# Startup load order, split input load and early shift products, with the window-mask matmuls regrouped

A Trainium2 kernel in raw Bass, reviewed for correctness before it was run.

## The reference

~~~python
import math
import jax
import jax.numpy as jnp
from jax import lax
import numpy as np
D_MODEL = 1024
BATCH = 1
SEQ = 256
DEPTH = 2
GRID_W = 64
CTX_LEN = 256
QBLK = 128
EPS = 1e-6
NEG_INF = -1e30
ROPE_DIM = 64
ROPE_BASE = 10000.0
N_MOD = 9
FFN_DIM = 2816
FFN_RES = 0.5
N_BRANCH = 3
DIFF_D = 64
DIFF_HEADS = D_MODEL // (2 * DIFF_D)
DIFF_V = 2 * DIFF_D
WIN_HEAD_DIM = 64
WIN_Q_HEADS = D_MODEL // WIN_HEAD_DIM
WIN_KV_HEADS = WIN_Q_HEADS // 4
WIN_GROUP = WIN_Q_HEADS // WIN_KV_HEADS
WINDOW = 128
WIN_SCALE = WIN_HEAD_DIM ** -0.5
MLA_HEADS = D_MODEL // 128
MLA_Q_RANK = 384
MLA_KV_RANK = 256
MLA_NOPE = 128
MLA_ROPE = ROPE_DIM
MLA_V = 128
MLA_SCALE = (MLA_NOPE + MLA_ROPE) ** -0.5
MIX_SPLITS = (
    DIFF_HEADS * 2 * DIFF_D,
    DIFF_HEADS * 2 * DIFF_D,
    DIFF_HEADS * DIFF_V,
    WIN_Q_HEADS * WIN_HEAD_DIM,
    WIN_KV_HEADS * WIN_HEAD_DIM,
    WIN_KV_HEADS * WIN_HEAD_DIM,
    MLA_Q_RANK,
    MLA_KV_RANK,
    MLA_ROPE,
    N_BRANCH * D_MODEL,
)
MIX_IN = sum(MIX_SPLITS)
MIX_CUTS = tuple(int(v) for v in np.cumsum(MIX_SPLITS)[:-1])
kernel_name = 'hybrid_diffusion_parallel_branch_block'
def rms_norm(x, g):
    xf = x.astype(jnp.float32)
    y = xf * lax.rsqrt(jnp.mean(xf * xf, axis=-1, keepdims=True) + EPS)
    return (y * g.astype(jnp.float32)).astype(x.dtype)
def modulate(x, shift, scale):
    return x * (1 + scale) + shift
def swiglu(x, w_in, w_out):
    a, b = jnp.split(x @ w_in, 2, axis=-1)
    return (jax.nn.silu(a) * b) @ w_out
def ffn_sublayer(t, shift, scale, gate, g_pre, g_post, w_in, w_out):
    y = swiglu(modulate(rms_norm(t, g_pre), shift, scale), w_in, w_out)
    return t + FFN_RES * gate * rms_norm(y, g_post)
def axial_rope_tables(n):
    rows = n // GRID_W
    row = jnp.repeat(jnp.arange(rows), GRID_W).astype(jnp.float32)
    col = jnp.tile(jnp.arange(GRID_W), rows).astype(jnp.float32)
    quarter = ROPE_DIM // 4
    inv_freq = 1.0 / (ROPE_BASE ** (jnp.arange(quarter, dtype=jnp.float32) / quarter))
    ang_r = row[:, None] * inv_freq
    ang_c = col[:, None] * inv_freq
    return (jnp.cos(ang_r), jnp.sin(ang_r), jnp.cos(ang_c), jnp.sin(ang_c))
def apply_rope2d(x, tabs):
    cr, sr, cc, sc = (t.reshape((1, t.shape[0]) + (1,) * (x.ndim - 3) + (t.shape[1],)) for t in tabs)
    xf = x.astype(jnp.float32)
    r1, r2, c1, c2 = jnp.split(xf, 4, axis=-1)
    out = jnp.concatenate([r1 * cr - r2 * sr, r2 * cr + r1 * sr,
                           c1 * cc - c2 * sc, c2 * cc + c1 * sc], axis=-1)
    return out.astype(x.dtype)
def maybe_rope(t, tabs):
    return t if tabs is None else apply_rope2d(t, tabs)
def project(hm, w_in):
    return jnp.split(hm @ w_in, MIX_CUTS, axis=-1)
def mixer_kv(parts, kv_norm_g, w_ukv, tabs):
    B, N = parts[0].shape[:2]
    a_k = maybe_rope(parts[1].reshape(B, N, DIFF_HEADS, 2, DIFF_D), tabs)
    a_v = parts[2].reshape(B, N, DIFF_HEADS, DIFF_V)
    b_k = maybe_rope(parts[4].reshape(B, N, WIN_KV_HEADS, WIN_HEAD_DIM), tabs)
    b_v = parts[5].reshape(B, N, WIN_KV_HEADS, WIN_HEAD_DIM)
    kv = (rms_norm(parts[7], kv_norm_g) @ w_ukv).reshape(B, N, MLA_HEADS, MLA_NOPE + MLA_V)
    c_kr = maybe_rope(parts[8], tabs)
    return (a_k, a_v, b_k, b_v, kv[..., :MLA_NOPE], c_kr, kv[..., MLA_NOPE:])
def mixer_q(parts, q_norm_g, w_uq, tabs):
    B, N = parts[0].shape[:2]
    a_q = maybe_rope(parts[0].reshape(B, N, DIFF_HEADS, 2, DIFF_D), tabs)
    b_q = maybe_rope(parts[3].reshape(B, N, WIN_KV_HEADS, WIN_GROUP, WIN_HEAD_DIM), tabs)
    q = (rms_norm(parts[6], q_norm_g) @ w_uq).reshape(B, N, MLA_HEADS, MLA_NOPE + MLA_ROPE)
    return (a_q, b_q, q[..., :MLA_NOPE], maybe_rope(q[..., MLA_NOPE:], tabs))
def diff_attend(q, k, v, lam):
    s = jnp.einsum('bqhnd,bkhnd->bhnqk', q, k, preferred_element_type=jnp.float32) / math.sqrt(DIFF_D)
    p = jax.nn.softmax(s, axis=-1)
    a = p[:, :, 0] - lam * p[:, :, 1]
    return jnp.einsum('bhqk,bkhe->bqhe', a.astype(v.dtype), v)
def sink_attend(q, segments, sink):
    B, Q = q.shape[:2]
    scores = []
    for k, v, mask in segments:
        s = jnp.einsum('bqhgd,bkhd->bhgqk', q, k, preferred_element_type=jnp.float32) * WIN_SCALE
        scores.append(s if mask is None else jnp.where(mask, s, NEG_INF))
    sink_col = jnp.broadcast_to(sink.astype(jnp.float32).reshape(1, WIN_KV_HEADS, WIN_GROUP, 1, 1),
                                (B, WIN_KV_HEADS, WIN_GROUP, Q, 1))
    p = jax.nn.softmax(jnp.concatenate(scores + [sink_col], axis=-1), axis=-1)
    outs = []
    start = 0
    for k, v, _ in segments:
        n = k.shape[1]
        outs.append(jnp.einsum('bhgqk,bkhd->bqhgd', p[..., start:start + n].astype(v.dtype), v))
        start += n
    return sum(outs[1:], outs[0])
def mla_attend(q_nope, q_rope, k_nope, k_rope, v):
    s = (jnp.einsum('bqhd,bkhd->bhqk', q_nope, k_nope, preferred_element_type=jnp.float32)
         + jnp.einsum('bqhr,bkr->bhqk', q_rope, k_rope, preferred_element_type=jnp.float32)) * MLA_SCALE
    p = jax.nn.softmax(s, axis=-1)
    return jnp.einsum('bhqk,bkhd->bqhd', p.astype(v.dtype), v)
def sweep_query_blocks(attend, qs, extra=()):
    S = qs[0].shape[1]
    nblk = S // QBLK
    blocks = tuple(jnp.moveaxis(q.reshape((q.shape[0], nblk, QBLK) + q.shape[2:]), 1, 0) for q in qs)
    out = lax.map(lambda xs: attend(*xs), blocks + tuple(extra))
    out = jnp.moveaxis(out, 0, 1)
    return out.reshape((out.shape[0], S) + out.shape[3:])
def band_blocks(t):
    B, S = t.shape[:2]
    nblk = S // QBLK
    tp = jnp.pad(t, [(0, 0), (QBLK, QBLK)] + [(0, 0)] * (t.ndim - 2))
    tp = tp.reshape((B, nblk + 2, QBLK) + t.shape[2:])
    band = jnp.concatenate([tp[:, :-2], tp[:, 1:-1], tp[:, 2:]], axis=2)
    return jnp.moveaxis(band, 1, 0)
def mix_latent(q, kv_lat, kv_ctx, lam, sink, band_mask, key_valid):
    a_q, b_q, c_qn, c_qr = q
    a_k, a_v, b_k, b_v, c_kn, c_kr, c_v = kv_lat
    ca_k, ca_v, cb_k, cb_v, cc_kn, cc_kr, cc_v = kv_ctx
    cat = lambda u, w: jnp.concatenate([u, w], axis=1)
    ka, va = cat(a_k, ca_k), cat(a_v, ca_v)
    ya = sweep_query_blocks(lambda qb: diff_attend(qb, ka, va, lam), (a_q,))
    yb = sweep_query_blocks(
        lambda qb, kb, vb, kvd: sink_attend(qb, ((kb, vb, band_mask & kvd[None, :]), (cb_k, cb_v, None)), sink),
        (b_q,), (band_blocks(b_k), band_blocks(b_v), key_valid))
    kn, kr, vc = cat(c_kn, cc_kn), cat(c_kr, cc_kr), cat(c_v, cc_v)
    yc = sweep_query_blocks(lambda qn, qr: mla_attend(qn, qr, kn, kr, vc), (c_qn, c_qr))
    return ya, yb, yc
def mix_context(q, kv_ctx, lam, sink):
    a_q, b_q, c_qn, c_qr = q
    a_k, a_v, b_k, b_v, c_kn, c_kr, c_v = kv_ctx
    ya = diff_attend(a_q, a_k, a_v, lam)
    yb = sink_attend(b_q, ((b_k, b_v, None),), sink)
    yc = mla_attend(c_qn, c_qr, c_kn, c_kr, c_v)
    return ya, yb, yc
def merge_branches(ya, yb, yc, gates, subln_g, lambda_init, branch_w, w_out):
    B, N = ya.shape[:2]
    ya = (rms_norm(ya, subln_g) * (1.0 - lambda_init)).reshape(B, N, DIFF_HEADS * DIFF_V)
    yb = yb.reshape(B, N, WIN_Q_HEADS * WIN_HEAD_DIM)
    yc = yc.reshape(B, N, MLA_HEADS * MLA_V)
    ga, gb, gc = jnp.split(jax.nn.sigmoid(gates), N_BRANCH, axis=-1)
    merged = ga * (ya @ branch_w[0]) + gb * (yb @ branch_w[1]) + gc * (yc @ branch_w[2])
    return merged @ w_out
def setup_inputs(seed: int = 0) -> dict:
    key = jax.random.key(seed)
    ks = jax.random.split(key, 19)
    nrm = lambda k, shape, scale: scale * jax.random.normal(k, shape, jnp.float32)
    return {
        'x': nrm(ks[0], (BATCH, SEQ, D_MODEL), 1.0),
        'c': nrm(ks[1], (BATCH, D_MODEL), 1.0),
        'ctx': nrm(ks[2], (BATCH, CTX_LEN, D_MODEL), 1.0),
        'c_ctx': nrm(ks[3], (D_MODEL,), 1.0),
        'ada_w': nrm(ks[4], (DEPTH, D_MODEL, N_MOD * D_MODEL), 0.3 * D_MODEL ** -0.5),
        'ada_b': nrm(ks[5], (DEPTH, N_MOD * D_MODEL), 0.02),
        'norm_g': 1.0 + nrm(ks[6], (DEPTH, 6, D_MODEL), 0.02),
        'ffn_w_in': nrm(ks[7], (DEPTH, 2, D_MODEL, 2 * FFN_DIM), D_MODEL ** -0.5),
        'ffn_w_out': nrm(ks[8], (DEPTH, 2, FFN_DIM, D_MODEL), FFN_DIM ** -0.5),
        'mix_w_in': nrm(ks[9], (DEPTH, D_MODEL, MIX_IN), D_MODEL ** -0.5),
        'diff_lambda': nrm(ks[10], (DEPTH, 4, DIFF_D), 0.1),
        'diff_subln_g': 1.0 + nrm(ks[11], (DEPTH, DIFF_V), 0.02),
        'win_sink': nrm(ks[12], (DEPTH, WIN_Q_HEADS), 0.5),
        'mla_q_norm_g': 1.0 + nrm(ks[13], (DEPTH, MLA_Q_RANK), 0.02),
        'mla_kv_norm_g': 1.0 + nrm(ks[14], (DEPTH, MLA_KV_RANK), 0.02),
        'mla_w_uq': nrm(ks[15], (DEPTH, MLA_Q_RANK, MLA_HEADS * (MLA_NOPE + MLA_ROPE)), MLA_Q_RANK ** -0.5),
        'mla_w_ukv': nrm(ks[16], (DEPTH, MLA_KV_RANK, MLA_HEADS * (MLA_NOPE + MLA_V)), MLA_KV_RANK ** -0.5),
        'branch_w': nrm(ks[17], (DEPTH, N_BRANCH, D_MODEL, D_MODEL), D_MODEL ** -0.5),
        'mix_w_out': nrm(ks[18], (DEPTH, D_MODEL, D_MODEL), D_MODEL ** -0.5),
    }
def reference(x, c, ctx, c_ctx, ada_w, ada_b, norm_g, ffn_w_in, ffn_w_out, mix_w_in,
              diff_lambda, diff_subln_g, win_sink, mla_q_norm_g, mla_kv_norm_g,
              mla_w_uq, mla_w_ukv, branch_w, mix_w_out):
    B, S, _ = x.shape
    tabs = axial_rope_tables(S)
    nblk = S // QBLK
    qq = jnp.arange(QBLK)[:, None]
    kk = jnp.arange(3 * QBLK)[None, :]
    band_mask = jnp.abs(kk - QBLK - qq) <= WINDOW
    kpos = jnp.arange(nblk)[:, None] * QBLK - QBLK + kk
    key_valid = (kpos >= 0) & (kpos < S)
    silu_c = jax.nn.silu(c)[:, None, :]
    silu_cc = jax.nn.silu(c_ctx)
    h = ctx
    for l in range(DEPTH):
        last = l == DEPTH - 1
        lambda_init = 0.8 - 0.6 * math.exp(-0.3 * l)
        mx = jnp.split(silu_c @ ada_w[l] + ada_b[l], N_MOD, axis=-1)
        mc = jnp.split(silu_cc @ ada_w[l] + ada_b[l], N_MOD, axis=-1)
        g = norm_g[l]
        dl = diff_lambda[l].astype(jnp.float32)
        lam = jnp.exp(jnp.sum(dl[0] * dl[1])) - jnp.exp(jnp.sum(dl[2] * dl[3])) + lambda_init
        x = ffn_sublayer(x, mx[0], mx[1], mx[2], g[0], g[1], ffn_w_in[l, 0], ffn_w_out[l, 0])
        h = ffn_sublayer(h, mc[0], mc[1], mc[2], g[0], g[1], ffn_w_in[l, 0], ffn_w_out[l, 0])
        px = project(modulate(rms_norm(x, g[2]), mx[3], mx[4]), mix_w_in[l])
        pc = project(modulate(rms_norm(h, g[2]), mc[3], mc[4]), mix_w_in[l])
        kv_x = mixer_kv(px, mla_kv_norm_g[l], mla_w_ukv[l], tabs)
        kv_c = mixer_kv(pc, mla_kv_norm_g[l], mla_w_ukv[l], None)
        q_x = mixer_q(px, mla_q_norm_g[l], mla_w_uq[l], tabs)
        ya, yb, yc = mix_latent(q_x, kv_x, kv_c, lam, win_sink[l], band_mask, key_valid)
        y = merge_branches(ya, yb, yc, px[9], diff_subln_g[l], lambda_init, branch_w[l], mix_w_out[l])
        x = x + mx[5] * rms_norm(y, g[3])
        if not last:
            q_c = mixer_q(pc, mla_q_norm_g[l], mla_w_uq[l], None)
            ca, cb, cc = mix_context(q_c, kv_c, lam, win_sink[l])
            yh = merge_branches(ca, cb, cc, pc[9], diff_subln_g[l], lambda_init, branch_w[l], mix_w_out[l])
            h = h + mc[5] * rms_norm(yh, g[3])
            h = ffn_sublayer(h, mc[6], mc[7], mc[8], g[4], g[5], ffn_w_in[l, 1], ffn_w_out[l, 1])
        x = ffn_sublayer(x, mx[6], mx[7], mx[8], g[4], g[5], ffn_w_in[l, 1], ffn_w_out[l, 1])
    return x
_drawn_inputs = setup_inputs
def setup_inputs(seed=0):
    import zlib
    import numpy as np
    out = dict(_drawn_inputs(seed))
    spreads = {}
    factors = {'norm_g': 5.389,
     'diff_lambda': 5.383,
     'diff_subln_g': 8.0,
     'win_sink': 8.0,
     'mla_q_norm_g': 8.0,
     'mla_kv_norm_g': 8.0}
    for name, (base, spread) in spreads.items():
        noise = np.random.default_rng([zlib.crc32(name.encode()), seed]).standard_normal(out[name].shape)
        drawn = base * np.exp(spread * noise) if base else spread * noise
        out[name] = jnp.asarray(drawn.astype(out[name].dtype))
    for name, factor in factors.items():
        out[name] = (out[name] * factor).astype(out[name].dtype)
    return out
~~~

## The kernel before

This version passed the check below.

Parts that the change does not touch are left out, as marked.

~~~python
import itertools
from contextlib import ExitStack
import numpy as np
import concourse.bass as bass
from concourse import mybir
F32 = mybir.dt.float32
F32R = mybir.dt.float32r
ALU = mybir.AluOpType
ACT = mybir.ActivationFunctionType
AX_X = mybir.AxisListType.X
P = 128
D = 1024
KC = D // P
S = 256
T = 512
LAYERS = 2
FFN = 2816
FC = FFN // P
N_MOD = 9
GRID_W = 64
ROPE = 64
EPS = 1e-6
NEG = -1e30
WINDOW = 128
Q_RANK, KV_RANK = 384, 256
QC, KVC = Q_RANK // P, KV_RANK // P
HEAD_SCALE = 64 ** -0.5
MLA_SCALE = (128 + 64) ** -0.5
LN_EXP = "natural_log_exp_and_others"
SILU = "silu_and_others"
EXP_TANH = "exp_and_others"
RAW = 4
SPLIT = 2
BANKS = 2
SCORE, TURN, OUT = 2, 6, 7
TOKEN_BANKS = {("v_b", 0): [2, 3], ("v_a", 0): [4, 5, 2, 3], ("v_b", 1): [4, 5], ("v_a", 1): [2, 3, 4, 5],
               ("uv", 0): [2, 3, 4, 5, 6, 7, 4, 5]}
STAT = 6
SHIFT_BANKS = [2, 3, 4, 5]
HALF_STAT = 7
HEAD = 8
BATCHES = 2
GROUP = 1024
FIRST_ADA = 2
ADA_PAIR = 2
ADA_RING = 2
# ... lines 47 to 76 left out
class Phase:
    def __init__(self, kind, layer, src=None, tokens=None, first=0, iters=0, groups=0, tiles=0, adds=None,
                 sub=None, post=None, pre=None, vectors=(), per_tile=1, dst=None, cols=0, x=None,
                 kpg=0, mode=None, blocks=0, nq=0, r=0, inside=(), scale=1.0, side=(), after=None, span=None,
                 head=False, fresh=False, products=(), half=False):
        self.kind, self.layer, self.src, self.tokens, self.first = kind, layer, src, tokens, first
        self.iters, self.groups, self.tiles, self.adds = iters, groups, tiles, dict(adds or {})
# ... lines 84 to 86 left out
        self.scale, self.side, self.after = scale, side, after
        self.span = slice(*(span or (0, tokens)))
        self.head, self.fresh, self.products, self.halved = head, fresh, products, half
        self.peel_first = self.peel_last = False
def ticks_of(ph):
    return ph.tiles if ph.kind == "latnorm" else 2 * ph.groups * ph.iters
# ... lines 93 to 112 left out
def make_plan():
# ... lines 114 to 117 left out
    def norm(layer, post, pre, tokens):
        adds = {"stat": int(bool(post)), "inv": bool(post) + bool(pre)}
        if post:
            adds.update(gated=KC if pre else BATCHES, x=KC if pre else BATCHES)
        if pre:
            adds.update(xsq=KC, xsum=KC, scaled=KC, xhi=KC, xlo=KC)
        add("norm", layer, post=post, pre=pre, tokens=tokens, adds=adds)
    def half_norm(layer, post, pre, half):
        adds = {"stat": 2, "inv": 2, "gated": BATCHES, "x": BATCHES, "xsq": BATCHES, "xsum": 3, "scaled": KC,
                "xhi": KC, "xlo": KC}
        return add("norm", layer, post=post, pre=pre, tokens=S, span=(half * S, half * S + S), adds=adds, half=True)
    def last_products(layer, post, pre, **kw):
        add("y", layer, span=(0, S), fresh=not kw.get("first", 0), **kw)
# ... lines 131 to 139 left out
    for layer in range(LAYERS):
        last = layer == LAYERS - 1
        nq = S if last else T
        def ffn(sub, tokens, post, pre, head=None):
            made = vectors[(layer, sub)]
            first = 0
            if head:
                products = add("head", layer, src="ffn_in", sub=sub, tokens=S, iters=1, groups=HEAD, tiles=HEAD,
                               head=True)
                half_norm(layer, *head, 1).products = (products,)
                add("ffn_in", layer, sub=sub, tokens=T, span=(S, T), iters=HEAD // 4, groups=4, tiles=4, head=True,
                    adds={"ghi": HEAD // 2, "glo": HEAD // 2})
                first = HEAD
# ... lines 153 to 156 left out
            if tokens == S:
                add("y", layer, iters=KC // 4, adds={"sq": KC, "acc": KC}, fresh=True, **kw)
                norm(layer, post, pre, tokens)
                return
            kw.update(iters=1, adds={"sq": KC // 2, "acc": KC // 2})
            add("y", layer, fresh=True, **kw)
            last_products(layer, post, pre, first=KC // 2, **kw)
        ffn(0, T, (layer, 0), (layer, 1), ((layer - 1, 2), (layer, 0)) if layer else None)
# ... lines 165 to 205 left out
        if last:
            add("y", layer, fresh=True, **kw)
            norm(layer, (layer, 1), (layer, 2), nq)
            ffn(2, nq, (layer, 2), None)
# ... lines 210 to 252 left out
    products = [ph for ph in plan if ph.iters]
    products[0].peel_first = True
    next(ph for ph in products if ph.kind == "rope").peel_first = True
    products[-1].peel_last = True
    return plan, g
def build(nc, io, silu_rows, x_kept, out):
    plan, all_groups = make_plan()
    lambda_init = [0.8 - 0.6 * float(np.exp(-0.3 * l)) for l in range(LAYERS)]
    with ExitStack() as ctx:
        def sb(name, shape, dt=F32):
            return ctx.enter_context(nc.sbuf_tensor(name, shape, dt))
# ... lines 264 to 305 left out
        KB = 1024
# ... lines 307 to 329 left out
        yblo = at("yblo", [P, 8, T], 56 * KB, F32R)
        v_c = at("v_c", [P, 4, D], 56 * KB)
        mhi = at("mhi", [P, KC, T], 56 * KB, F32R)
        k_b = at("k_b", [P, 2, T], 72 * KB)
        v_b = at("v_b", [P, 4, 256], 76 * KB)
        qr = at("qr", [P, 4, T], 72 * KB)
        mlo = at("mlo", [P, KC, T], 72 * KB, F32R)
        lat = at("lat", [P, QC + KVC, T], 80 * KB)
        llo = at("llo", [P, QC + KVC, T], 80 * KB, F32R)
        turned_c = at("turned_c", [P, 2, 2, T], 80 * KB)
        kr = at("kr", [P, T], 90 * KB)
        turned_a = at("turned_a", [P, 2, T], 92 * KB)
        turned_b0 = at("turned_b0", [P, 2, T], 92 * KB)
        lsq = at("lsq", [P, QC + KVC, T], 96 * KB)
        lhi = at("lhi", [P, QC + KVC, T], 96 * KB, F32R)
        rch = at("rch", [P, 8, 4, 2], 110 * KB + 1536)
        ysum = at("ysum", [P, 8, 4], 110 * KB + 1792)
        yinv = at("yinv", [P, 2, 4], 110 * KB + 1920)
        yvar = at("yvar", [P, 2, 4], 110 * KB + 1952)
        yfac = at("yfac", [P, 2, 4], 110 * KB + 1984)
        ident_r = at("ident_r", [P, P], 110 * KB, F32R)
        mask_r = at("mask_r", [P, 2, P], 110 * KB + 512, F32R)
        ps = ctx.enter_context(nc.psum_tensor("ps", [P, 8, 512], F32))
        def sem(name):
            return ctx.enter_context(nc.semaphore(name))
        raw_loaded = [sem(f"raw_loaded{s}") for s in range(RAW)]
        shift_w_loaded = [sem(f"shift_w_loaded{s}") for s in range(KC // ADA_PAIR)]
        scale_w_loaded = [sem(f"scale_w_loaded{s}") for s in range(KC)]
        ada_loaded = [sem(f"ada_loaded{s}") for s in range(ADA_RING)]
        x_loaded = sem("x_loaded")
        c_loaded = sem("c_loaded")
        biases_loaded = sem("biases_loaded")
        consts_loaded = sem("consts_loaded")
        consts_made = sem("consts_made")
        silu_c = sem("silu_c")
        silu_rows_made = sem("silu_rows_made")
        silu_rows_stored = sem("silu_rows_stored")
        c_all_loaded = sem("c_all_loaded")
        c_spread = sem("c_spread")
        hi_ready = sem("hi_ready")
        lo_ready = sem("lo_ready")
        group_used = sem("group_used")
        bank_free = [sem(f"bank_free{b}") for b in range(HEAD)]
        first_shift = sem("first_shift")
        shifts_made = sem("shifts_made")
        ada_dot = sem("ada_dot")
        done = {name: sem(f"{name}_done") for name in (
            "ghi", "glo", "gated", "xsq", "xsum", "sq", "acc", "stat", "inv", "x", "scaled", "xhi",
            "xlo", "rope", "m", "mhi", "mlo", "vk", "lsq", "lstat", "lln", "linv", "lvar", "lt", "lhi", "llo",
            "score", "bias", "exp", "prob", "turned", "pt", "pv", "yraw", "ysq", "yln", "yinv", "yfactor",
            "yscaled", "yturned", "yback", "yhi", "ylo", "ybhi", "yblo", "ln", "refined", "made")}
        rope_mul = sem("rope_mul")
        x_stored = sem("x_stored")
        x_back = sem("x_back")
        mask_rounded = sem("mask_rounded")
        tanh_made = sem("tanh_made")
        first_done = sem("first_done")
        acc_zero = sem("acc_zero")
        lam_sum = sem("lam_sum")
# ... lines 389 to 411 left out
        def residual(ph, c):
            return base(ph, "x") + (c * BATCHES // KC if ph.halved else c) + 1
        def batch(t, ph, b):
            return t[:, b * KC // BATCHES:(b + 1) * KC // BATCHES, ph.span]
        def streams(span):
            return range(span.start // S, span.stop // S)
        def sl(s):
            return slice(s * S, (s + 1) * S)
        def source(ph, i, j):
            w = io[ph.src or ph.kind][ph.layer]
            def pick(ap, index):
                if isinstance(index, int):
# ... lines 424 to 506 left out
        def last_unit(ph, b):
            return (b + 1) * ph.per_block - 1
        def keys(qt):
            return 0 if qt < S // P else S // P
        def turns(ph):
            return 1 if ph.mode == "a" else 2
        def first_key(ph, u):
            return keys(ph.units[u][1])
        def of_c(t, ph, b):
            pair, half = divmod(b, ph.nq // S)
            return t[:, 2 * pair:2 * pair + 2, half * S:(half + 1) * S]
        def turned(ph, u, n):
            if ph.mode == "a":
# ... lines 520 to 527 left out
        def act_attention(act, ph):
            units, nq, many, l = ph.units, ph.nq, turns(ph), ph.layer
            shift = nb if ph.mode == "b" else mx
            def exp(u):
# ... lines 532 to 536 left out
                for n in range(2):
                    last = act.activation(prob(u)[:, n, 0:nk], ps[:, SCORE + 2 * e + n, 0:nk], ACT.Exp,
                                          bias=shift[:, e, n:n + 1], accum_out=sm[:, r, n:n + 1])
                last.then_inc(done["exp"], 1)
# ... lines 541 to 600 left out
        def dve_attention(dve, ph, step):
            units, nq, l = ph.units, ph.nq, ph.layer
            rows = nq // P
            def biases(u):
                b = units[u][0]
                e, nk = u % 2, T - first_key(ph, u) * P
                dve.wait_ge(done["score"], base(ph, "score") + u + 1)
                largest = dve.tensor_reduce(mx[:, e, :], ps[:, SCORE + 2 * e:SCORE + 2 * e + 2, 0:nk], AX_X, ALU.max,
                                            negate=True)
                if ph.mode == "b":
                    step(largest)
# ... lines 612 to 677 left out
        def pe_attention(pe, ph):
            units, many = ph.units, turns(ph)
            q, k, v = {"a": (qk_a[:, 0:8, :], qk_a[:, 8:16, :], v_a), "b": (q_b, k_b, v_b), "c": (qn, kn, v_c)}[ph.mode]
            pe.wait_ge(done["rope"], base(ph, "rope") - (ph.mode == "a"))
            pe.wait_ge(done["vk"], base(ph, "vk") - (6 if ph.mode == "c" else 0))
            if ph.mode == "c":
                for b in range(BANKS):
                    pe.wait_ge(bank_free[b], tiles_before(ph, b))
            wait(pe, done["exp"], base(ph, "exp"))
            if ph.mode == "b":
                pe.wait_ge(mask_rounded, ph.layer + 1)
            def scores(u):
                b, kc = units[u][0], first_key(ph, u)
                e, nk, ks = u % 2, T - kc * P, slice(kc * P, T)
                wait(pe, done["exp"], base(ph, "exp") + u - 1 if u >= 2 else 0)
                qt = units[u][1]
                cols = slice(qt * P, (qt + 1) * P)
                if ph.mode == "c":
                    for n in range(2):
                        pe.matmul(ps[:, SCORE + 2 * e + n, 0:nk], q[:, 2 * b + n, cols], k[:, 2 * b + n, ks],
                                  start=True, stop=False)
                for n in range(2):
                    o = ps[:, SCORE + 2 * e + n, 0:nk]
                    half = slice(64 * n, 64 * n + 64)
                    if ph.mode == "c":
                        last = pe.matmul(o, qr[half, b, cols], kr[half, ks], start=False, stop=True)
                    else:
                        kb = b if ph.mode == "a" else b // 4
                        masked = ph.mode == "b" and kc == 0
                        last = pe.matmul(o, q[half, b, cols], k[half, kb, ks], start=True, stop=not masked)
                        if masked:
                            other = (1 - qt) * P
                            last = pe.matmul(ps[:, SCORE + 2 * e + n, other:other + P], ident_r[:, :], mask_r[:, qt, :],
                                             start=False, stop=True)
                last.then_inc(done["score"], 1)
            def turn(u, n):
                nk = T - first_key(ph, u) * P
                pe.wait_ge(done["prob"], base(ph, "prob") + u + 1)
                wait(pe, done["pt"], base(ph, "pt") + many * u + n)
                if ph.mode == "a":
                    wait(pe, done["yback"], base(ph, "yback") + sum(last_unit(ph, b) + 5 < u for b in range(8)))
                for c in range(nk // P):
                    cs = slice(c * P, (c + 1) * P)
                    last = pe.transpose(ps[:, TURN, cs], prob(u)[:, n, cs], ident[:, :])
                last.then_inc(done["turned"], 1)
            def weighted(u):
                b, kc0 = units[u][0], first_key(ph, u)
                pe.wait_ge(done["pt"], base(ph, "pt") + many * (u + 1))
                if u % ph.per_block == 0:
                    wait(pe, done["yraw"], base(ph, "yraw") + u // ph.per_block)
                pieces = [(n, kc) for n in range(many) for kc in range(kc0, T // P)]
                if ph.mode == "b":
                    pieces = [(n, kc) for kc in range(kc0, T // P) for n in range(many)]
                for n, kc in pieces:
                        rows = slice(64 * n, 64 * n + 64) if ph.mode == "b" else slice(0, P)
                        first = {"a": b, "b": b // 4, "c": 2 * b + n}[ph.mode] * P + rows.start
                        vs = slice(first, first + rows.stop - rows.start)
                        qt = units[u][1]
                        to = n * S + qt % 2 * P if ph.mode == "c" else qt * P
                        p = turned(ph, u, n)[:, (kc - kc0) * P:(kc - kc0 + 1) * P]
                        a, w = (p, v[:, kc, vs]) if ph.mode == "a" else (v[:, kc, vs], p)
                        last = pe.matmul(ps[rows, OUT, to:to + P], a, w, start=kc == kc0, stop=kc == T // P - 1)
                last.then_inc(done["pv"], 1)
            def turn_output(b):
# ... lines 742 to 744 left out
                for t in range(ph.nq // P):
                    cs = slice(t * P, (t + 1) * P)
                    last = pe.transpose(ps[:, TURN, cs], yraw[:, b % 2, cs], ident[:, :])
                last.then_inc(done["yturned"], 1)
# ... lines 749 to 763 left out
                if ph.mode == "a":
                    for b in ended(ph, s - 5):
                        turn_output(b)
                yield
        def pool_attention(pool, ph):
            nq = ph.nq
            yield
            for s in range(ph.steps):
                for b in ended(ph, s - 4):
                    pool.wait_ge(done["yfactor"], base(ph, "yfactor") + b + 1)
                    rows = nq // P
                    part = yraw[:, b % 2, 0:nq].rearrange("p (t c) -> p t c", t=rows)
                    factors = yfac[:, b % 2, 0:rows].unsqueeze(2).to_broadcast([P, rows, P])
                    pool.tensor_tensor(part, part, factors, ALU.mult).then_inc(done["yscaled"], 1)
                yield
                for b in ended(ph, s - 6):
                    pool.wait_ge(done["yhi"], base(ph, "yhi") + b + 1)
                    pool.tensor_tensor(yalo[:, b, 0:nq], ya[:, b, 0:nq], yahi[:, b, 0:nq].bitcast(F32),
                                       ALU.subtract).then_inc(done["ylo"], 1)
                yield
        @block.sync
        def _(sp):
            sp.dma_start(cvec[:, :, :], io["cvec"]).then_inc(c_loaded, 16)
            sp.dma_start(c_all[:, :], io["c_rows"].to_broadcast([P, 2 * D])).then_inc(c_all_loaded, 16)
            def load_shift_w(pair):
                some = slice(pair * ADA_PAIR, (pair + 1) * ADA_PAIR)
                sp.dma_start(shift_w[:, some, :], io["shift_w"][pair]).then_inc(shift_w_loaded[pair], 16)
            def load_scale_w(block):
                sp.dma_start(scale_w[:, block, :], io["scale_w"][block]).then_inc(scale_w_loaded[block], 16)
            for block in range(KC // 2):
                load_scale_w(block)
            sp.dma_start(x[:, :, :], io["x"]).then_inc(x_loaded, 16)
            for block in range(KC // 2, KC):
                load_scale_w(block)
            sp.dma_start(ada_b[:, :, :, :, :], io["ada_b"]).then_inc(biases_loaded, 16)
            sp.dma_start(norm_g[:, :, :, :, :], io["norm_g"]).then_inc(biases_loaded, 16)
            for pair in range(KC // ADA_PAIR):
                load_shift_w(pair)
            sp.wait_ge(silu_rows_made, 2)
            sp.dma_start(silu_rows, c_all[0:1, :]).then_inc(silu_rows_stored, 16)
            def group_loads(ph, i):
                for j in range(ph.groups):
                    g = Idx(ph.g + j, ph.groups, i)
                    wait(sp, lo_ready, g.val(1 - RAW))
                    src, n = source(ph, i, j)
                    sp.dma_start(raw[:, g.ring(RAW), 0:n], src).then_inc(raw_loaded[g.ring(RAW)], 16)
            for ph in plan:
                if ph.iters and ph.head:
                    for i in range(ph.iters):
                        group_loads(ph, i)
                elif ph.iters:
                    run(sp, ph, lambda i, ph=ph: group_loads(ph, i))
            for b in range(BATCHES):
                some = slice(b * KC // BATCHES, (b + 1) * KC // BATCHES)
                sp.wait_ge(done["x"], base(plan[-1], "x") + b + 1)
                sp.dma_start(out[:, some, :], x[:, some, 0:S]).then_inc(stored, 16)
            sp.wait_ge(stored, 16 * BATCHES)
        @block.gpsimd
        def _(pool):
            def add_square(n, number, cols):
                pool.wait_ge(done["sq"], n.val(1))
                wait(pool, done["acc"], n.val())
                pool.tensor_tensor(acc[:, cols], acc[:, cols], tmp[:, number, cols], ALU.add)\
                    .then_inc(done["acc"], 1)
            def squares_added(ph):
                for tile in range(ph.iters * ph.tiles):
                    add_square(Idx(base(ph, "sq") + tile, 0, 0), tile % 2, ph.span)
            def spill(ph):
                pool.wait_ge(done["x"], residual(ph, KC - 1))
                many = S if ph.layer == LAYERS - 1 else T
                pool.dma_start(x_kept[:, :, 0:many], x[:, :, 0:many]).then_inc(x_stored, 16)
            def load_ada(block):
                index = block.val()
                src = io["ada_rows"][index] if isinstance(index, int) else \
                    io["ada_rows"][bass.ds(index, 1)].rearrange("o p n -> (o p) n")
                slot = block.ring(ADA_RING)
                pool.dma_start(ada[:, slot, :], src).then_inc(ada_loaded[slot], 16)
# ... lines 841 to 878 left out
            for dst, name in small:
                pool.dma_start(dst[tuple([slice(None)] * len(dst.shape))], io[name]).then_inc(consts_loaded, 16)
            pool.dma_start(sink[:, :, :].rearrange("p l n -> p (l n)"),
                           io["sink"].to_broadcast([P, LAYERS * 16])).then_inc(consts_loaded, 16)
            for j in range(ADA_RING):
                load_ada(Idx(j, 0, 0))
# ... lines 885 to 928 left out
        def _(act):
# ... lines 930 to 959 left out
            def act_tile(ph, i, j):
# ... lines 961 to 972 left out
                if ph.kind == "rope":
# ... lines 974 to 976 left out
                    if tk == T:
                        last = act.activation(rope_dst(ph, i, j, slice(S, T)), out[:, S:T], ACT.Copy, scale=ph.scale)
                    last.then_inc(free, 1)
                elif ph.dst == "lat":
                    c = ph.first + j
                    if c == 0:
                        act.wait_ge(done["made"], base(ph, "made"))
                        act.activation(ident_r[:, :], ident[:, :], ACT.Copy)
                        act.activation(mask_r[:, :, :], mask[:, :, :], ACT.Copy).then_inc(mask_rounded, 1)
                    act.activation(lsq[:, c, 0:tk], out, ACT.Square).then_inc(done["lsq"], 1)
                    act.activation(lat[:, c, 0:tk], out, ACT.Copy).then_inc(free, 1)
# ... lines 988 to 1088 left out
                inverse(HALF_STAT, ph.span, D, base(ph, "stat") + 2)
                yield
                yield
                for c in range(0, KC, 2):
                    normed_high(ph, c)
                    normed_high(ph, c + 1)
                    yield
            use_table(SILU)
            act.wait_ge(c_loaded, 16)
            act.activation(cvec[:, :, :], cvec[:, :, :], ACT.Silu).then_inc(silu_c, 1)
            act.wait_ge(c_all_loaded, 16)
            for s in range(2):
                row = c_all[:, s * D:(s + 1) * D]
                act.activation(row, row, ACT.Silu).then_inc(silu_rows_made, 1)
            use_table(LN_EXP)
            act.wait_ge(consts_made, 2)
            for ph in plan:
                tk = ph.tokens
                if ph.kind == "norm" and ph.halved:
                    beside(act_norm(ph), itertools.chain(*[act_products(part) for part in ph.products]))
                elif ph.overlapped:
                    pass
                elif ph.kind == "norm":
                    if ph.post:
                        inverse(STAT, ph.span, D, base(ph, "stat") + 1)
                    if ph.pre:
                        for c in range(KC):
                            if ph.post:
                                act.wait_ge(done["x"], residual(ph, c))
                            elif c == 0:
                                act.wait_ge(x_loaded, 16)
                            if c < 2:
                                wait(act, done["acc"], base(ph, "acc"))
                            else:
                                act.wait_ge(done["xsum"], base(ph, "xsum") + c - 1)
                            act.activation(tmp[:, c % 2, 0:tk], x[:, c, 0:tk], ACT.Square)\
                               .then_inc(done["xsq"], 1)
                        inverse(STAT, ph.span, D, base(ph, "xsum") + KC, "xsum")
                        if not ph.post:
                            split_hi(Idx(0, 0, 0))
                        for c in range(KC):
                            if not ph.post:
                                act.wait_ge(shifts_made, c // ADA_PAIR + 1)
                            normed_high(ph, c)
                elif ph.kind == "ffn_in":
                    use_table(SILU)
                    def body(i, ph=ph, tk=tk):
                        for j in range(2):
                            g = Idx(ph.g + 2 * j, ph.groups, i)
                            split_hi(g.plus(1))
                            split_hi(g.plus(2))
                            a, b = bank(ph, i, 2 * j), bank(ph, i, 2 * j + 1)
                            act.wait_ge(group_used, last_group(ph, i, 2 * j).val(1))
                            act.activation(tmp[:, 0, 0:tk], ps[:, a.ring(BANKS), 0:tk], ACT.Silu)\
                               .then_inc(bank_free[a.ring(BANKS)], 1)
                            act.wait_ge(bank_free[b.ring(BANKS)], b.lap(BANKS, 1))
                            act.activation(chunk(ghi, Idx(ph.first // 2 + j, 2, i), tk), tmp[:, 1, 0:tk], ACT.Copy)\
                               .then_inc(done["ghi"], 1)
                    if ph.head:
                        for i in range(ph.iters):
# ... lines 1149 to 1197 left out
        def _(dve):
# ... lines 1199 to 1215 left out
            def dve_tile(ph, i, j):
# ... lines 1217 to 1225 left out
                if ph.kind == "rope":
# ... lines 1227 to 1232 left out
                    dve.wait_ge(rope_mul, r.val(1))
                    dve.tensor_tensor(rope_dst(ph, i, j, slice(0, S)),
                                      acc[:, r.ring(2) * S:(r.ring(2) + 1) * S], b, ALU.add)\
                       .then_inc(done["rope"], 1)
# ... lines 1237 to 1313 left out
            def first_scales():
# ... lines 1315 to 1323 left out
                step(scale_or_gate(dve, 0, 1))
            def shift_biased(pair):
                some = slice(pair * ADA_PAIR, (pair + 1) * ADA_PAIR)
                dve.wait_ge(first_shift, pair + 1)
                src = ps[:, SHIFT_BANKS[pair], 0:2 * ADA_PAIR].rearrange("p (c n) -> p c n", n=2)
                dve.tensor_tensor(mods[:, 0, 0, some, :], src, ada_b[:, 0, 0, some, :], ALU.add)\
                   .then_inc(shifts_made, 1)
            def small_constants():
# ... lines 1332 to 1366 left out
            def residual_added(ph, b):
                many = [P, KC // BATCHES, S]
                dve.tensor_tensor(batch(work, ph, b), batch(work, ph, b),
                                  inv[:, ph.span].unsqueeze(1).to_broadcast(many), ALU.mult).then_inc(done["gated"], 1)
# ... lines 1371 to 1427 left out
            def finish_vectors(ph):
                first = ada_order.index(ph.vectors[0]) * KC
                last = first + len(ph.vectors) * KC
                dve.wait_ge(ada_dot, 2 * last)
                span = slice(2 * (FIRST_ADA * KC + first), 2 * (FIRST_ADA * KC + last))
                step(dve.tensor_tensor(mods_flat[:, span], mods_flat[:, span], ada_b_flat[:, span], ALU.add))
                for l, m in ph.vectors:
# ... lines 1435 to 1439 left out
            for ph in plan:
# ... lines 1441 to 1445 left out
                elif ph.kind == "norm":
                    if ph.post:
                        newton(step, dve, base(ph, "inv") + 1, STAT, ph.span, D)
                        residual_ready(ph)
                        if not ph.pre:
                            for b in range(BATCHES):
                                residual_added(ph, b)
                            continue
# ... lines 1454 to 1458 left out
                    if ph.pre:
# ... lines 1460 to 1467 left out
                        for c in range(KC):
                            if c + 2 < KC:
                                scaled(ph, c + 2)
                                if not ph.post and c % ADA_PAIR == 0:
                                    shift_biased(c // ADA_PAIR + 1)
                            if not ph.post:
                                dve.wait_ge(shifts_made, c // ADA_PAIR + 1)
                            normed_low(ph, c)
                    if not ph.post:
# ... lines 1477 to 1559 left out
        def _(pe):
            def shift_products(blocks):
                pe.wait_ge(silu_c, 1)
                for block in blocks:
                    if block % ADA_PAIR == 0:
                        pe.wait_ge(shift_w_loaded[block // ADA_PAIR], 16)
                    for c in range(KC):
                        pair, n = divmod(block, ADA_PAIR)
                        last = pe.matmul(ps[:, SHIFT_BANKS[pair], 2 * n:2 * n + 2],
                                         shift_w[:, block, c * P:(c + 1) * P], cvec[:, c, :],
                                         start=c == 0, stop=c == KC - 1)
                last.then_inc(first_shift, 1)
            def stat(ph, before):
                wait(pe, done["refined"], base(ph, "inv") + before)
                wait(pe, done["pt"], base(ph, "pt"))
                pe.matmul(ps[:, STAT, 0:ph.tokens], ones[:, :], acc[:, 0:ph.tokens], start=True, stop=True)\
                  .then_inc(done["stat"], 1)
            def group_pieces(ph, j):
# ... lines 1578 to 1597 left out
            def group_products(ph, i, j):
# ... lines 1599 to 1601 left out
                for tile, c, col, start, stop in pieces:
# ... lines 1603 to 1615 left out
                    w = whi[:, s, col:col + P]
                    pe.matmul(o, w, hi[:, first + c, ph.span], start=start, stop=False)
                    pe.matmul(o, w, lo[:, first + c, ph.span], start=False, stop=False)
                yield
                pe.wait_ge(lo_ready, g.val(1))
                for tile, c, col, start, stop in pieces:
                    hi, lo, first, _, _ = moving(ph, tile)
                    n = bank(ph, i, tile)
                    last = pe.matmul(ps[:, n.ring(BANKS), ph.span], wlo[:, s, col:col + P], hi[:, first + c, ph.span],
                                     start=False, stop=stop)
                    if stop and len({piece[0] for piece in pieces}) == 2 and tile == pieces[0][0]:
                        last.then_inc(first_done, 1)
# ... lines 1628 to 1648 left out
            def token_products(ph, i, j):
# ... lines 1650 to 1654 left out
                for low in range(2):
# ... lines 1656 to 1658 left out
                    for t in blocks:
# ... lines 1660 to 1662 left out
                        for c in range(ph.kpg):
                            kc = first + j * ph.kpg + c
                            if ph.x == "x" and i == 0 and t == blocks[0] and not low:
                                pe.wait_ge(done["xlo"], base(ph, "xlo") - KC + kc + 1)
                            cols = slice(c * ph.cols, (c + 1) * ph.cols)
                            tokens = slice(t * P, (t + 1) * P)
                            if low:
                                last = pe.matmul(o, hi[:, kc, tokens], wlo[:, s, cols], start=False,
                                                 stop=j == ph.groups - 1 and c == ph.kpg - 1)
                            else:
                                pe.matmul(o, hi[:, kc, tokens], whi[:, s, cols], start=j == 0 and c == 0,
                                          stop=False)
                                pe.matmul(o, lo[:, kc, tokens], whi[:, s, cols], start=False, stop=False)
                last.then_inc(group_used, 1)
                yield
# ... lines 1678 to 1681 left out
            def pe_norm(ph):
                def total(parts):
                    for part in parts:
                        last = pe.matmul(ps[:, HALF_STAT, ph.span], ones[:, :], part, start=part is parts[0],
                                         stop=part is parts[-1])
                    last.then_inc(done["stat"], 1)
                pe.wait_ge(done["acc"], base(ph, "acc"))
                pe.wait_ge(done["refined"], base(ph, "inv"))
                wait(pe, done["yraw"], base(ph, "yraw"))
                wait(pe, bank_free[HALF_STAT], ph.heads)
                total([acc[:, ph.span]])
                for slot in range(9):
                    yield
                pe.wait_ge(done["xsum"], base(ph, "xsum") + 3)
                pe.wait_ge(done["refined"], base(ph, "inv") + 1)
                total([squares[:, c, :] for c in range(2)])
                for slot in range(4):
                    yield
                pe.wait_ge(done["refined"], base(ph, "inv") + 2)
                yield
            for ph in plan:
                if ph.kind == "norm" and ph.halved:
                    beside(pe_norm(ph), itertools.chain(*[pe_products(part) for part in ph.products]))
                elif ph.overlapped:
                    pass
                elif ph.kind == "norm":
                    if ph.post:
                        pe.wait_ge(done["acc"], base(ph, "acc"))
                        stat(ph, 0)
                    if ph.pre:
                        wait(pe, done["refined"], base(ph, "inv") + (1 if ph.post else 0))
                        for c in range(KC):
                            pe.wait_ge(done["xsq"], base(ph, "xsq") + c + 1)
                            pe.matmul(ps[:, STAT, 0:ph.tokens], ones[:, :], tmp[:, c % 2, 0:ph.tokens],
                                      start=c == 0, stop=c == KC - 1).then_inc(done["xsum"], 1)
                    if not ph.post:
                        for first in range(0, KC, ADA_PAIR):
                            shift_products(range(first, first + ADA_PAIR))
                elif ph.kind == "attn":
                    interleave(ph, pe_attention(pe, ph), pe_tiles(ph))
                elif ph.kind == "v":
                    wait(pe, done["exp"], base(ph, "exp"))
                    wait(pe, done["pt"], base(ph, "pt"))
                    wait(pe, done["yback"], base(ph, "yback"))
                    wait(pe, done["yraw"], base(ph, "yraw"))
                    for i in range(ph.iters):
                        for j in range(ph.groups):
                            for half in token_products(ph, i, j):
                                pass
                elif ph.iters and not ph.overlapped:
                    if ph is lambda_beside:
                        pe.wait_ge(consts_made, 2 + 2 * LAYERS)
                        pe.wait_ge(done["refined"], 1)
                        pe.matmul(ps[:, STAT, 0:2 * LAYERS], ones[0:64, :],
                                  dprod[:, :, :].rearrange("p l n -> p (l n)"), start=True, stop=True)\
                          .then_inc(lam_sum, 1)
                    def body(i, ph=ph):
                        for j in range(ph.groups):
                            for half in group_products(ph, i, j):
                                pass
                    if ph.head:
                        for i in range(ph.iters):
                            body(i)
                    else:
                        run(pe, ph, body)
def blocked(w):
# ... lines 1748 to 1756 left out
def layout(x, c, ctx, c_ctx, ada_w, ada_b, norm_g, ffn_w_in, ffn_w_out, mix_w_in, diff_lambda, diff_subln_g,
           win_sink, mla_q_norm_g, mla_kv_norm_g, mla_w_uq, mla_w_ukv, branch_w, mix_w_out):
    L = LAYERS
# ... lines 1760 to 1762 left out
    a["c_rows"] = np.concatenate([c[0], c_ctx])[None, :]
    a["shift_w"] = blocked(ada_w[0][:, :D]).reshape(-1, ADA_PAIR, P, D).transpose(0, 2, 1, 3)
    a["scale_w"] = ada_w[0][:, D:2 * D].T.reshape(-1, P, D)
    a["ada_rows"] = ada_w.transpose(0, 2, 1).reshape(-1, P, D)[FIRST_ADA * KC:]
# ... lines 1767 to 1811 left out
def kernel(**inputs):
    import concourse.bacc as bacc
    from concourse.bass_utils import run_bass_kernel_spmd
    arrays = layout(**{name: np.asarray(t) for name, t in inputs.items()})
    nc = bacc.Bacc("TRN2", target_bir_lowering=False, num_devices=1)
    io = {name: nc.dram_tensor(f"in_{name}", t.shape, F32, kind="ExternalInput").ap()
          for name, t in arrays.items()}
    out = nc.dram_tensor("out", (P, KC, S), F32, kind="ExternalOutput").ap()
    silu_rows = nc.dram_tensor("silu_rows", (1, 2 * D), F32).ap()
    x_kept = nc.dram_tensor("x_kept", (P, KC, T), F32).ap()
    build(nc, io, silu_rows, x_kept, out)
    r = run_bass_kernel_spmd(nc, [{f"in_{name}": t for name, t in arrays.items()}], core_ids=[0])
    y = r.results[0]["out"]
    return y.transpose(2, 1, 0).reshape(1, S, D)
~~~

## The change

The change shortens the start of the kernel. The input `x` is loaded in two halves with a semaphore each, the first pair of shift weights is loaded early, and TensorE computes that pair's products while it waits for the first squares. The other three shift pairs are loaded after the silu rows are stored. In window attention the two half-array score matmuls are issued back to back, and the two mask matmuls follow them.

~~~diff
--- before.py
+++ after.py
@@ -355,9 +355,9 @@
         raw_loaded = [sem(f"raw_loaded{s}") for s in range(RAW)]
         shift_w_loaded = [sem(f"shift_w_loaded{s}") for s in range(KC // ADA_PAIR)]
         scale_w_loaded = [sem(f"scale_w_loaded{s}") for s in range(KC)]
         ada_loaded = [sem(f"ada_loaded{s}") for s in range(ADA_RING)]
-        x_loaded = sem("x_loaded")
+        x_loaded = [sem(f"x_loaded{b}") for b in range(BATCHES)]
         c_loaded = sem("c_loaded")
         biases_loaded = sem("biases_loaded")
         consts_loaded = sem("consts_loaded")
         consts_made = sem("consts_made")
@@ -704,12 +704,13 @@
                     else:
                         kb = b if ph.mode == "a" else b // 4
                         masked = ph.mode == "b" and kc == 0
                         last = pe.matmul(o, q[half, b, cols], k[half, kb, ks], start=True, stop=not masked)
-                        if masked:
-                            other = (1 - qt) * P
-                            last = pe.matmul(ps[:, SCORE + 2 * e + n, other:other + P], ident_r[:, :], mask_r[:, qt, :],
-                                             start=False, stop=True)
+                if ph.mode == "b" and kc == 0:
+                    other = (1 - qt) * P
+                    for n in range(2):
+                        last = pe.matmul(ps[:, SCORE + 2 * e + n, other:other + P], ident_r[:, :], mask_r[:, qt, :],
+                                         start=False, stop=True)
                 last.then_inc(done["score"], 1)
             def turn(u, n):
                 nk = T - first_key(ph, u) * P
                 pe.wait_ge(done["prob"], base(ph, "prob") + u + 1)
@@ -789,19 +790,27 @@
                 some = slice(pair * ADA_PAIR, (pair + 1) * ADA_PAIR)
                 sp.dma_start(shift_w[:, some, :], io["shift_w"][pair]).then_inc(shift_w_loaded[pair], 16)
             def load_scale_w(block):
                 sp.dma_start(scale_w[:, block, :], io["scale_w"][block]).then_inc(scale_w_loaded[block], 16)
-            for block in range(KC // 2):
-                load_scale_w(block)
-            sp.dma_start(x[:, :, :], io["x"]).then_inc(x_loaded, 16)
-            for block in range(KC // 2, KC):
+            def load_x(b):
+                some = slice(b * KC // BATCHES, (b + 1) * KC // BATCHES)
+                sp.dma_start(x[:, some, :], io["x"][:, some, :]).then_inc(x_loaded[b], 16)
+            load_scale_w(0)
+            load_scale_w(1)
+            load_shift_w(0)
+            load_scale_w(2)
+            load_scale_w(3)
+            load_x(0)
+            load_scale_w(4)
+            load_x(1)
+            for block in range(5, KC):
                 load_scale_w(block)
             sp.dma_start(ada_b[:, :, :, :, :], io["ada_b"]).then_inc(biases_loaded, 16)
             sp.dma_start(norm_g[:, :, :, :, :], io["norm_g"]).then_inc(biases_loaded, 16)
-            for pair in range(KC // ADA_PAIR):
-                load_shift_w(pair)
             sp.wait_ge(silu_rows_made, 2)
             sp.dma_start(silu_rows, c_all[0:1, :]).then_inc(silu_rows_stored, 16)
+            for pair in range(1, KC // ADA_PAIR):
+                load_shift_w(pair)
             def group_loads(ph, i):
                 for j in range(ph.groups):
                     g = Idx(ph.g + j, ph.groups, i)
                     wait(sp, lo_ready, g.val(1 - RAW))
@@ -1114,10 +1123,10 @@
                     if ph.pre:
                         for c in range(KC):
                             if ph.post:
                                 act.wait_ge(done["x"], residual(ph, c))
-                            elif c == 0:
-                                act.wait_ge(x_loaded, 16)
+                            elif c * BATCHES % KC == 0:
+                                act.wait_ge(x_loaded[c * BATCHES // KC], 16)
                             if c < 2:
                                 wait(act, done["acc"], base(ph, "acc"))
                             else:
                                 act.wait_ge(done["xsum"], base(ph, "xsum") + c - 1)
@@ -1707,16 +1716,18 @@
                 elif ph.kind == "norm":
                     if ph.post:
                         pe.wait_ge(done["acc"], base(ph, "acc"))
                         stat(ph, 0)
+                    else:
+                        shift_products(range(ADA_PAIR))
                     if ph.pre:
                         wait(pe, done["refined"], base(ph, "inv") + (1 if ph.post else 0))
                         for c in range(KC):
                             pe.wait_ge(done["xsq"], base(ph, "xsq") + c + 1)
                             pe.matmul(ps[:, STAT, 0:ph.tokens], ones[:, :], tmp[:, c % 2, 0:ph.tokens],
                                       start=c == 0, stop=c == KC - 1).then_inc(done["xsum"], 1)
                     if not ph.post:
-                        for first in range(0, KC, ADA_PAIR):
+                        for first in range(ADA_PAIR, KC, ADA_PAIR):
                             shift_products(range(first, first + ADA_PAIR))
                 elif ph.kind == "attn":
                     interleave(ph, pe_attention(pe, ph), pe_tiles(ph))
                 elif ph.kind == "v":
~~~

## The check

The check is the build for the chip, then a run in the instruction-level simulator with its race detector on. The run must end, and the outputs must be finite and agree with the reference within bounds. The ways it can end:

A. it passes
B. a data race: two accesses to the same memory (SBUF, PSUM or DRAM) that nothing orders, a PSUM bank conflict among them
C. a semaphore race: a wait that different increments can meet, or an increment or clear that is not ordered with a wait and can change what the wait sees
D. deadlock or hang: instructions wait on each other for ever, whether the build finds the cycle, the simulator stops, or the run times out
E. NaN or inf turns up in an output or on the way
F. wrong values: finite, but they differ from the reference by more than the check allows
G. a read of memory that was never written or still holds another tile's data, or an access out of bounds
H. the build refuses the kernel: no space, an operand or instruction that the hardware rules do not allow, or a check of the builder such as low-precision accumulation
I. the chip stops the program with an error

## The review, before the run

**Input load.** `load_x(b)` copies chunks 0–3 and 4–7, each with its own semaphore and one increment of 16. ScalarE waits when `c * BATCHES % KC == 0`, which holds at c = 0 and c = 4, with indices 0 and 1. It therefore squares chunks 0–3 after the first half lands and 4–7 after the second. VectorE's later use of `x` follows the inverse. The inverse waits for all eight `xsum` matmuls, which wait for all eight `xsq`, so it also follows both loads. `io["x"]` was copied whole into `x[:, :, :]`, so the three-index slice fits. No shown line still passes `x_loaded` as a single semaphore; a use in the omitted lines would break the build.

**Shift weights.** Each `shift_w_loaded[pair]` still gets one DMA of 16. Pair 0 goes early and pairs 1–3 go later, so each pair is loaded once. The old loads had no wait in front of them, so issuing pair 0 earlier removes no ordering. Pairs 1–3 now follow `sp.wait_ge(silu_rows_made, 2)`. ScalarE makes those two increments after `c_loaded` and `c_all_loaded`, whose DMAs are the first two that SP issues. Nothing there waits on shift products, so there is no cycle.

**TensorE order.** The new `else` belongs to `if ph.post`, so it runs in the same phase as the old `if not ph.post`. It issues blocks 0–1, and the later loop issues blocks 2–3, 4–5 and 6–7. `first_shift` rises once per call, four in all, in pair order, as `dve.wait_ge(first_shift, pair + 1)` expects. TensorE now waits for `silu_c` and `shift_w_loaded[0]` before the `xsum` matmuls. ScalarE raises `silu_c` before the norm, and the DMA waits for nothing.

`first_shift >= 1` no longer implies that the sums are finished. A reader of `inv`, or a writer of `tmp`, must get that order from the `xsum`/inverse chain. ScalarE's chunk waits and `inverse(STAT, ph.span, D, base(ph, "xsum") + KC, "xsum")` supply it.

**PSUM at startup.** Pair 0 writes bank 2, the statistic uses bank 6, and pairs 1–3 use banks 3–5. VectorE may read bank 2 while TensorE writes bank 6 or 3, which are different banks. Inside bank 2 the second block's `start` clears status bits only. The first block is complete and its columns are disjoint, so its data stays, as the Trainium skill's PSUM page states.

**`ones` and `cvec`.** The early products read `cvec` after `silu_c` and do not read `ones`. The sums read `ones` after `xsq`, which follows ScalarE's `consts_made` wait.

**Window scores.** For `kc == 0` both score matmuls use `stop=not masked`, leaving groups open in banks `SCORE + 2 * e` and the next one. Each then receives its mask with `start=False, stop=True`. The groups lie in different banks, so the second `start` cannot clear the first group's bits. Mode "c" already keeps two such groups open.

The mask columns `other:other + P` lie inside the 512 columns written first, and the order of additions in each bank is unchanged. For `kc == 2` there is no mask and `stop` is true. `last` is the final matmul in every mode, so `score` still rises once per unit and after both banks are complete. The adjacent 64-row matmuls write different banks, as mode "a" already does.

**Later users of the buffers.** The raw loads still come after all shift loads on SP, and their first four had no wait on `lo_ready` before either. Reuse of the shift region has to follow TensorE's last pair, whose place relative to later phases is unchanged. The added semaphore count is one.

The place that deserves the least trust is the early `shift_products(range(ADA_PAIR))`, because omitted code could have relied on `first_shift` following the sums. The visible chains give that order without it.

Chances: A 92%, B 3%, C 1%, D 1%, E 0.5%, F 1%, G 0.5%, H 1%, I 0%.

Forecast: A.

## The result

The version passed the check. It also gave the right result on a Trainium2 chip.

## An earlier try

An earlier version of this change failed with a semaphore race:

~~~text
SemaphoreRace: Activation (I-2317) waits for semaphore $118 x_loaded >= 16, which can be met by SP (I-104) (incremented it to 16) and also by SP (I-106) (incremented it to 32): on hardware the wait may pass after either.
~~~

From that version to this one:

~~~diff
--- before.py
+++ after.py
@@ -350,19 +350,19 @@
         ident_r = at("ident_r", [P, P], 110 * KB, F32R)
         mask_r = at("mask_r", [P, 2, P], 110 * KB + 512, F32R)
         ps = ctx.enter_context(nc.psum_tensor("ps", [P, 8, 512], F32))
         def sem(name):
             return ctx.enter_context(nc.semaphore(name))
         raw_loaded = [sem(f"raw_loaded{s}") for s in range(RAW)]
         shift_w_loaded = [sem(f"shift_w_loaded{s}") for s in range(KC // ADA_PAIR)]
         scale_w_loaded = [sem(f"scale_w_loaded{s}") for s in range(KC)]
         ada_loaded = [sem(f"ada_loaded{s}") for s in range(ADA_RING)]
-        x_loaded = sem("x_loaded")
+        x_loaded = [sem(f"x_loaded{b}") for b in range(BATCHES)]
         c_loaded = sem("c_loaded")
         biases_loaded = sem("biases_loaded")
         consts_loaded = sem("consts_loaded")
         consts_made = sem("consts_made")
         silu_c = sem("silu_c")
         silu_rows_made = sem("silu_rows_made")
         silu_rows_stored = sem("silu_rows_stored")
         c_all_loaded = sem("c_all_loaded")
         c_spread = sem("c_spread")
@@ -787,19 +787,19 @@
             sp.dma_start(cvec[:, :, :], io["cvec"]).then_inc(c_loaded, 16)
             sp.dma_start(c_all[:, :], io["c_rows"].to_broadcast([P, 2 * D])).then_inc(c_all_loaded, 16)
             def load_shift_w(pair):
                 some = slice(pair * ADA_PAIR, (pair + 1) * ADA_PAIR)
                 sp.dma_start(shift_w[:, some, :], io["shift_w"][pair]).then_inc(shift_w_loaded[pair], 16)
             def load_scale_w(block):
                 sp.dma_start(scale_w[:, block, :], io["scale_w"][block]).then_inc(scale_w_loaded[block], 16)
             def load_x(b):
                 some = slice(b * KC // BATCHES, (b + 1) * KC // BATCHES)
-                sp.dma_start(x[:, some, :], io["x"][:, some, :]).then_inc(x_loaded, 16)
+                sp.dma_start(x[:, some, :], io["x"][:, some, :]).then_inc(x_loaded[b], 16)
             load_scale_w(0)
             load_scale_w(1)
             load_shift_w(0)
             load_scale_w(2)
             load_scale_w(3)
             load_x(0)
             load_scale_w(4)
             load_x(1)
             for block in range(5, KC):
@@ -1119,19 +1119,19 @@
                     pass
                 elif ph.kind == "norm":
                     if ph.post:
                         inverse(STAT, ph.span, D, base(ph, "stat") + 1)
                     if ph.pre:
                         for c in range(KC):
                             if ph.post:
                                 act.wait_ge(done["x"], residual(ph, c))
                             elif c * BATCHES % KC == 0:
-                                act.wait_ge(x_loaded, 16 * (c * BATCHES // KC + 1))
+                                act.wait_ge(x_loaded[c * BATCHES // KC], 16)
                             if c < 2:
                                 wait(act, done["acc"], base(ph, "acc"))
                             else:
                                 act.wait_ge(done["xsum"], base(ph, "xsum") + c - 1)
                             act.activation(tmp[:, c % 2, 0:tk], x[:, c, 0:tk], ACT.Square)\
                                .then_inc(done["xsq"], 1)
                         inverse(STAT, ph.span, D, base(ph, "xsum") + KC, "xsum")
                         if not ph.post:
                             split_hi(Idx(0, 0, 0))
~~~

## Which parts matter

Each of these was run through the same check:

- the change without its part at lines 708 to 711 (from `if masked:`) of the kernel before: passed the check

## Why

**The two halves of `x`.** This is the place where the outcome turned. `load_x(b)` raises `x_loaded[b]` by 16, once for each half. ScalarE waits when `c * BATCHES % KC == 0`. With `BATCHES` 2 and `KC` 8 that holds at c = 0 and c = 4, with indices 0 and 1. ScalarE works in order, so chunks 1–3 and 5–7 stand behind those two waits. Each wait can be met by one DMA only.

The earlier try had the same loads and one semaphore, with waits at 16 and 32. The diff from that try to this version changes only the semaphore list, the increment and the wait, so the mask and shift parts were already in it. It was refused at the wait for 16, which the first DMA meets at 16 and the second at 32.

The Trainium skill's page "DMA: Bandwidth & Descriptors" explains the rule: a DMA's count arrives as separate steps from the engines that carry it, so two DMAs in flight can together reach 16 before the first has landed. Squares of chunks 0–3 could then read bytes still missing. `load_scale_w(4)` between the two loads orders nothing, since it has its own semaphore and SP does not wait on it. Only the wait at 16 was doubtful; 32 means both halves have landed.

**The early shift products.** TensorE, in the norm without `post`, now runs `shift_products(range(ADA_PAIR))` before the sums, and the later loop starts at `ADA_PAIR`. That makes four calls and four increments of `first_shift`, in pair order. VectorE's `dve.wait_ge(first_shift, pair + 1)` therefore still names the right pair.

If the later loop still began at 0, pair 0 would run twice. The value 2 would then be reached before pair 1 was computed, and VectorE could read bank 3 too early (not run). If SP's second loop still began at 0, `shift_w_loaded[0]` would rise twice against a wait for 16, the pattern refused in the earlier try (not run).

No cycle arises. In ScalarE's code, `silu_c` and the silu rows come before the norm's squares, and they wait for `c_loaded` and `c_all_loaded`, the first two DMAs SP issues. In TensorE's code the early products come before the sums and wait only for `silu_c` and `shift_w_loaded[0]`. SP issues that load with no wait before it. Pairs 1–3 wait behind `silu_rows_made`, which needs no TensorE result.

Pair 0 uses bank 2, the statistic bank 6 and the later pairs banks 3–5, so no accumulation group shares a bank with an open one.

**The mask matmuls.** For mode "b" with `kc == 0`, each score matmul opens a group with `stop=not masked`. The two groups lie in banks `SCORE + 2 * e` and the next. The second `start` therefore cannot clear the first group's written-bits, and each mask then adds to its own scores. The mask columns are 128–255 for `qt` 0 and 0–127 for `qt` 1, inside the 512 columns written. The increment of `score` stays on the final matmul. On the last score matmul instead, it would let VectorE reduce a bank that TensorE was still adding to (not run).

The version without this part also passed, so the load and shift changes hold with either mask order.

**Not settled.** The mask part without the load changes was not run. No timing is shown, so whether either part saves time is open. Several readers of `x`, `inv` and the shift region lie in lines left out. For those, the passing run with the race detector is the evidence.

## On a chip

The version also gave the right result on a Trainium2 chip, which adds to the simulator pass for the inputs used. A chip run does not show every order in which DMA completions can arrive. For the two halves of `x`, the separate semaphores cover that by the code and by the rule on the Trainium skill's DMA page.

## The review in hindsight

The forecast of A was right. The deciding step was the one on the input load: two halves "with its own semaphore and one increment of 16", and waits at c = 0 and c = 4 with indices 0 and 1. That is exactly where the earlier try differed and failed.

The counts for `first_shift` and for the shift loads, and the argument that the two mask groups lie in different banks, also stand. The version without the mask part passed as well, which agrees with the claim that the regrouping keeps the order of additions in each bank.

The ranking of risk is not contradicted. The review gave the least trust to the early shift products, where omitted lines left a doubt. The only failure shown came from the input load of an earlier try, which the review did not judge. It recorded the separate semaphores without saying why they are needed: a running total short of 32 on one semaphore does not show which of two DMAs in flight has landed.

## What to carry to other kernels

When one DMA is split into several so that a consumer can start on the first piece, give each piece in flight its own semaphore. A shared one with waits at 16 and 32 was refused here as a semaphore race, because increments of both DMAs in flight can make up the first 16. When a loop's first trip is moved earlier, check that the remaining loop skips it on every engine, and count increments against the consumer's waits. When matmuls of open accumulation groups are reordered, check that the groups lie in different banks or quadrants and that the increment stays on the last write.
